# A change to a kernel

A Trainium2 kernel in Tile. Each change is traced through the code before it is run; then its result is given, and at the end why.

## The inputs

From the reference program:

~~~python
D_MODEL = 1024
BATCH = 1
SEQ = 256
DEPTH = 2
MIX_WIDTH = D_MODEL
POOL_WIDTH = D_MODEL // 2
POOL_WINDOWS = (2, 4, 8, 16)
POOL_GROUPS = len(POOL_WINDOWS)
POOL_GC = POOL_WIDTH // POOL_GROUPS
HEAD_DIM = 64
NSA_HEADS = (MIX_WIDTH - POOL_WIDTH) // HEAD_DIM
KV_GROUPS = 2
HEADS_PER_GROUP = NSA_HEADS // KV_GROUPS
N_BRANCH = 3
CMP_LEN = 32
CMP_STRIDE = 16
SEL_LEN = 64
SEL_TOPN = 16
WINDOW = 512
Q_BLOCK = 128
D_FF = 4 * D_MODEL
ROPE_THETA = 10000.0
EPS = 1e-6
NEG = -1e30
FORCED_SCORE = 1e4
Q_COLS = NSA_HEADS * HEAD_DIM
KV_COLS = KV_GROUPS * HEAD_DIM
GATE_COLS = NSA_HEADS * N_BRANCH
IN_COLS = POOL_WIDTH + Q_COLS + 2 * N_BRANCH * KV_COLS + GATE_COLS
kernel_name = "hybrid_pool_nsa_adaln_trunk"
_drawn_inputs = setup_inputs
def setup_inputs(seed: int = 0) -> dict:
    key = jax.random.key(seed)
    ks = jax.random.split(key, 20)
    f32 = jnp.float32
    L, D = DEPTH, D_MODEL
    nrm = lambda k, shape, s: jax.random.normal(k, shape, f32) * s
    return {
        "x": nrm(ks[0], (BATCH, SEQ, D), 1.0),
        "c": nrm(ks[1], (BATCH, D), 1.0),
        "w_mod": nrm(ks[2], (L, D, 6 * D), 0.5 * D ** -0.5),
        "b_mod": nrm(ks[3], (L, 6 * D), 0.01),
        "norm1": 1.0 + nrm(ks[4], (L, D), 0.05),
        "norm2": 1.0 + nrm(ks[5], (L, D), 0.05),
        "w_in": nrm(ks[6], (L, D, IN_COLS), D ** -0.5),
        "pool_w": nrm(ks[7], (L, POOL_GROUPS, POOL_GC, POOL_GC), POOL_GC ** -0.5),
        "pool_scale": 0.5 + nrm(ks[8], (L, POOL_WIDTH), 0.1),
        "q_norm": 1.0 + nrm(ks[9], (L, HEAD_DIM), 0.05),
        "k_norm": 1.0 + nrm(ks[10], (L, N_BRANCH, HEAD_DIM), 0.05),
        "cmp_pe": nrm(ks[11], (L, 2, CMP_LEN, HEAD_DIM), 0.5),
        "cmp_w1": nrm(ks[12], (L, 2, CMP_LEN * HEAD_DIM, HEAD_DIM), (CMP_LEN * HEAD_DIM) ** -0.5),
        "cmp_w2": nrm(ks[13], (L, 2, HEAD_DIM, HEAD_DIM), HEAD_DIM ** -0.5),
        "w_out": nrm(ks[14], (L, MIX_WIDTH, D), MIX_WIDTH ** -0.5),
        "w_ff1": nrm(ks[15], (L, D, D_FF), D ** -0.5),
        "w_ff2": nrm(ks[16], (L, D_FF, D), D_FF ** -0.5),
    }
def setup_inputs(seed=0):
    import zlib
    import numpy as np
    out = dict(_drawn_inputs(seed))
    spreads = {}
    factors = {'norm1': 6.2, 'q_norm': 8.0, 'k_norm': 8.0}
    for name, (base, spread) in spreads.items():
        noise = np.random.default_rng([zlib.crc32(name.encode()), seed]).standard_normal(out[name].shape)
        drawn = base * np.exp(spread * noise) if base else spread * noise
        out[name] = __import__('jax').numpy.asarray(drawn.astype(out[name].dtype))
    for name, factor in factors.items():
        out[name] = (out[name] * factor).astype(out[name].dtype)
    return out
~~~

## The kernel

This version passes the check below. Lines that stand in the diff are not repeated here, as marked.

~~~python
import math
from contextlib import ExitStack
import numpy as np
import concourse.bass as bass
import concourse.tile as tile
from concourse import mybir
from concourse._compat import with_exitstack
F32 = mybir.dt.float32
F32R = mybir.dt.float32r
BF16 = mybir.dt.bfloat16
AF = mybir.ActivationFunctionType
ALU = mybir.AluOpType
AX = mybir.AxisListType
L, D, S, P = 2, 1024, 256, 128
NT = S // P
KD = D // P
DFF = 4096
KF = DFF // P
# ... lines 19 to 29 stand in the diff
    return ap.bitcast(F32)
@with_exitstack
def trunk(ctx: ExitStack, tc: tile.TileContext, ins, out):
    nc = tc.nc
    V, A, G, T, SP = nc.vector, nc.scalar, nc.gpsimd, nc.tensor, nc.sync
    const = ctx.enter_context(tc.tile_pool(name="const", bufs=1))
    state = ctx.enter_context(tc.tile_pool(name="state", bufs=1))
    wraw = ctx.enter_context(tc.tile_pool(name="wraw", bufs=6))
    wsp = ctx.enter_context(tc.tile_pool(name="wsp", bufs=5))
    small = ctx.enter_context(tc.tile_pool(name="small", bufs=2))
    ps = ctx.enter_context(tc.tile_pool(name="ps", bufs=2, space=bass.MemoryType.PSUM))
    def bank(tag, bufs, name):
        return ps.tile([P, 512], F32, tag=tag, bufs=bufs, name=name)
    def acc_bank(name):
        return bank("acc", 2, name)
    def s_bank(name):
        return bank("s", 4, name)
    def t_bank(name):
        return bank("t", 2, name)
    ident = const.tile([P, P], F32, name="ident")
    SP.dma_start(ident, ins["ident"])
    ccol = const.tile([P, KD], F32, name="ccol")
    SP.dma_start(ccol, ins["c"])
    vec = const.tile([P, L, NV], F32, name="vec")
    SP.dma_start(vec, ins["vec"])
    xT = state.tile([P, KD, S], F32, name="xT")
    SP.dma_start(xT, ins["x"])
    ones = const.tile([P, 2], F32, name="ones")
    V.memset(ones, 1.0)
    mhalf = const.tile([P, 12], F32, name="mhalf")
    V.memset(mhalf, -0.5)
    ce = const.tile([P, KD], F32, name="ce")
    A.activation(ce, ccol, AF.Exp, scale=-1.0)
    V.tensor_scalar(ce, ce, 1.0, None, op0=ALU.add)
    V.reciprocal(ce, ce)
    V.tensor_mul(ce, ce, ccol)
    cb = const.tile([P, D], F32, name="cb")
    for h in range(2):
        pc = t_bank("pc")
        for k in range(4):
            T.matmul(pc[:, k * P:(k + 1) * P], ce[:, 4 * h + k:4 * h + k + 1].to_broadcast([P, P]), ident,
                     start=True, stop=True)
        A.copy(cb[:, h * 512:(h + 1) * 512], pc)
    mod = const.tile([P, L, 48], F32, name="mod")
    def mod_block(l, b):
        w = wraw.tile([P, NA], F32, tag="raw", name="wm")
        SP.dma_start(w[:, :D], ins["w_mod"][l, b])
        V.scalar_tensor_tensor(w[:, :D], w[:, :D], 1.0, cb, op0=ALU.mult, op1=ALU.mult,
                               accum_out=mod[:, l, b:b + 1])
# ... lines 79 to 86 stand in the diff
        hi = wsp.tile([P, NA], F32R, tag="hi", name="hi")
        lo = wsp.tile([P, NA], F32R, tag="lo", name="lo")
        A.copy(hi[:, :n], w[:, :n])
        V.tensor_tensor(lo[:, :n], w[:, :n], raw(hi[:, :n]), op=ALU.subtract)
        return hi[:, :n], lo[:, :n]
    def mm3(o, lhs, rhs, start, stop, **kw):
        T.matmul(o, lhs[0], rhs[0], start=start, stop=False, **kw)
        T.matmul(o, lhs[0], rhs[1], start=False, stop=False, **kw)
        T.matmul(o, lhs[1], rhs[0], start=False, stop=stop, **kw)
    def sumsq_chunk(acc, k):
        sq = small.tile([P, S], F32, tag="sq", name="sq")
        A.activation(sq, xT[:, k], AF.Square)
        if k == 0:
            G.tensor_copy(acc, sq)
        elif k < KD - 1:
            G.tensor_add(acc, acc, sq)
        return sq
    def rnorm(acc, sq):
        pss = t_bank("pss")
        for t in range(NT):
            ts = slice(t * P, (t + 1) * P)
            T.matmul(pss[:, 2 * t:2 * t + 2], acc[:, ts], ones, start=True, stop=False)
            T.matmul(pss[:, 2 * t:2 * t + 2], sq[:, ts], ones, start=False, stop=True)
        v = small.tile([P, 2], F32, tag="v", name="v")
        V.tensor_scalar(v, pss[:, 0:4:2], 1.0 / D, EPS, op0=ALU.mult, op1=ALU.add)
        r = small.tile([P, 2], F32, tag="r", name="r")
        G.tensor_tensor(r, v, mhalf[:, :2], op=ALU.pow)
        pr = t_bank("pr")
        for t in range(NT):
            T.matmul(pr[:, t * P:(t + 1) * P], r[:, t:t + 1].to_broadcast([P, P]), ident, start=True, stop=True)
# ... lines 117 to 134 stand in the diff
        sq = sumsq_chunk(acc0, k)
    rb = rnorm(acc0, sq)
    late = {}
    def late_consts():
# ... lines 139 to 145 stand in the diff
        late["identb"] = const.tile([P, P], BF16, name="identb")
# ... lines 147 to 176 stand in the diff
            ca = rp.tile([P, NT, 3, HD], F32, name="ca")
            sb = rp.tile([P, NT, 3, HD], F32, name="sb")
            for t in range(NT):
                for tab, src, go in ((ca, cosT, 0), (sb, sinT, 3)):
                    G.tensor_mul(tab[:, t], src[:, t], gain[:, l, go:go + 3])
            def by_type(a):
                return ((a[:, :8].unsqueeze(1), 0, 1, 8), (a[:, 8:].rearrange("p (y h) d -> p y h d", y=2), 1, 2, 2))
            def mul_tab(o, a, tab, c):
# ... lines 185 to 211 stand in the diff
                            sb[:, t], slice(32 * h, 32 * h + 32))
# ... lines 213 to 239 stand in the diff
            SP.dma_start(w2, ins["cmp_w2"][l])
# ... lines 241 to 250 stand in the diff
            for m in range(16):
                T.matmul(ph[:, :62], w1[:, m], tb[:, m], start=(m == 0), stop=(m == 15))
            cx = ap.tile([P, 30], F32, name="cx")
            for kv in range(2):
                hs = slice(kv * HD, (kv + 1) * HD)
                V.tensor_copy(cx[hs], ph[hs, 30 * kv:30 * kv + 30])
                V.tensor_scalar(cx[hs], cx[hs], ph[hs, 60 + kv:61 + kv], None, op0=ALU.add)
            cy = ap.tile([P, 30], F32, name="cy")
            A.activation(cy, cx, AF.Exp, scale=-1.0)
            V.tensor_scalar(cy, cy, 1.0, None, op0=ALU.add)
            V.reciprocal(cy, cy)
            V.tensor_mul(cy, cy, cx)
            pkv = t_bank("pkv")
            T.matmul(pkv[:30, :P], cy, w2, start=True, stop=True)
            kv_s = ap.tile([30, 2, HD], F32, name="kvs")
            V.tensor_copy(kv_s, pkv[:30, :P].rearrange("p (a d) -> p a d", a=2))
            kq = ap.tile([30, HD], F32, name="kq")
            kss = ap.tile([30, 1], F32, name="kss")
            A.activation(kq, kv_s[:, 0], AF.Square, accum_out=kss)
            V.tensor_scalar(kss, kss, 1.0 / HD, EPS, op0=ALU.mult, op1=ALU.add)
            krs = ap.tile([30, 1], F32, name="krs")
            G.tensor_tensor(krs, kss, mhalf[:30, :1], op=ALU.pow)
            ck = ap.tile([30, 2, HD], F32, name="ck")
            V.tensor_mul(ck, late["cmpc"], late["cmpg"][:, l])
            kn = ap.tile([30, HD], F32, name="kn")
            V.tensor_scalar(kn, kv_s[:, 0], krs, None, op0=ALU.mult)
            kr = ap.tile([30, HD], F32, name="kr")
            for h in range(2):
                V.tensor_mul(kr[:, 32 * h:32 * h + 32], kn[:, 32 - 32 * h:64 - 32 * h], ck[:, 1, 32 * h:32 * h + 32])
            V.tensor_mul(kn, kn, ck[:, 0])
            V.tensor_add(kn, kn, kr)
            kbd = ap.tile([30, 2, HD], F32, name="kbd")
            for g in range(2):
                V.tensor_scalar(kbd[:, g], kn, late["half"][:, g:g + 1], None, op0=ALU.mult)
            pkc = t_bank("pkc")
            T.transpose(pkc[:, :30], kbd.rearrange("p g d -> p (g d)"), ident[:30, :30])
            kcT = ap.tile([P, 30], F32, name="kcT")
            V.tensor_copy(kcT, pkc[:, :30])
            pv = t_bank("pv")
            T.matmul(pv[:120, :HD], late["rep"], kv_s[:, 1], start=True, stop=True)
            vrep = ap.tile([120, HD], F32, name="vrep")
            V.tensor_copy(vrep, pv[:120, :HD])
            bv = ap.tile([120, 8, HD], F32, name="bv")
            V.tensor_mul(bv, vrep.unsqueeze(1).to_broadcast([120, 8, HD]),
                         late["bmask"].unsqueeze(2).to_broadcast([120, 8, HD]))
            oc = []
            for t in range(NT):
                pc = t_bank("psc")
                for j in range(4):
                    T.matmul(pc[:, 30 * j:30 * j + 30], qT[:, j, t * P:(t + 1) * P], kcT, start=True, stop=True)
                sc = ab.tile([P, 8, NCMP], F32, tag="sc", name="sc")
                V.tensor_add(sc, pc[:, :120].rearrange("p (h n) -> p h n", n=NCMP),
                             late["cmask"][:, t, 0].unsqueeze(1).to_broadcast([P, 8, NCMP]))
                mx = ab.tile([P, 8], F32, tag="mx", name="mx")
                V.tensor_reduce(mx, sc, axis=AX.X, op=ALU.max)
                V.tensor_sub(sc, sc, mx.unsqueeze(2).to_broadcast([P, 8, NCMP]))
                A.activation(sc, sc, AF.Exp)
                sm = ab.tile([P, 8], F32, tag="sm", name="sm")
                V.tensor_reduce(sm, sc, axis=AX.X, op=ALU.add)
                V.reciprocal(sm, sm)
                V.tensor_mul(sm, sm, gate[:, t, 0:8])
                V.tensor_mul(sc, sc, sm.unsqueeze(2).to_broadcast([P, 8, NCMP]))
                V.tensor_mul(sc, sc, late["cmask"][:, t, 1].unsqueeze(1).to_broadcast([P, 8, NCMP]))
                pt = t_bank("pct")
                T.transpose(pt[:120, :P], sc.rearrange("p h n -> p (h n)"), ident)
                pT = ab.tile([120, P], F32, tag="pcT", name="pcT")
                V.tensor_copy(pT, pt[:120, :P])
                po = t_bank("poc")
                T.matmul(po, pT, bv.rearrange("p h d -> p (h d)"), start=True, stop=True)
                o = ap.tile([P, 512], F32, name=f"oc{t}")
                A.copy(o, po)
                oc.append(o)
            def attend(t):
                po = [s_bank(f"po{b}") for b in range(2)]
                nk = t + 1
                sums = ap.tile([P, 2, 8], F32, name=f"sums{t}")
                for j in range(4):
                    for g in range(2):
                        hd = 2 * j + g
                        gs = slice(g * HD, (g + 1) * HD)
                        sc = s_bank("sc")
                        n = nk * P
                        s3 = sc[:, :2 * n].rearrange("p (b k) -> p b k", b=2)
                        for kb in range(nk):
                            ks = slice(kb * P, (kb + 1) * P)
                            T.matmul(s3[:, :, ks], qT[gs, j, t * P:(t + 1) * P], kT[gs, :, ks],
                                     start=True, stop=kb < t)
                        T.matmul(s3[:, :, t * P:], late["identb"],
                                 late["diagb"].unsqueeze(1).to_broadcast([P, 2, P]), start=False, stop=True)
                        nm = ab.tile([P, 2], F32, tag="nm", bufs=3, name="nm")
                        V.tensor_reduce(nm, s3, axis=AX.X, op=ALU.max, negate=True)
                        p = ab.tile([P, 2, S], F32, tag="p", bufs=3, name="p")
                        for b in range(2):
                            A.activation(p[:, b, :n], s3[:, b], AF.Exp, bias=nm[:, b:b + 1],
                                         accum_out=sums[:, b, hd:hd + 1])
                        pt = t_bank("pt")
                        for b in range(2):
                            for kb in range(nk):
                                i = b * nk + kb
                                T.transpose(pt[:, i * P:(i + 1) * P], p[:, b, kb * P:(kb + 1) * P], ident)
                        pT = ab.tile([P, 4, P], F32, tag="pT", bufs=3, name="pT")
# ... lines 352 to 360 stand in the diff
                for b in range(2):
                    tmp = ab.tile([P, 8, HD], F32, tag="ot", name="ot")
                    V.tensor_mul(tmp, po[b].rearrange("p (h d) -> p h d", d=HD),
                                 co[:, b].unsqueeze(2).to_broadcast([P, 8, HD]))
                    V.tensor_add(oc[t], oc[t], tmp.rearrange("p h d -> p (h d)"))
                pt = t_bank("pot")
                for j in range(4):
# ... lines 368 to 404 stand in the diff
                    for n2 in range(2):
                        n = 2 * nb + n2
# ... lines 407 to 444 stand in the diff
                    hi, lo = load_split(ins["w_ff2"][l, n, b], D)
                    for k in range(8):
                        ws = slice(k * P, (k + 1) * P)
# ... lines 448 to 466 stand in the diff
    inv = f(10000.0) ** (-np.arange(half, dtype=f) * f(2.0) / f(HD))
    def rot(pos):
        ang = pos.astype(f)[:, None] * inv[None, :]
        c, s = np.cos(ang), np.sin(ang)
        return np.concatenate([c, c], 1).astype(f), np.concatenate([-s, s], 1).astype(f)
    c, s = rot(np.arange(S))
    scale = f(1.0 / math.sqrt(HD))
    by_tok = lambda a: np.ascontiguousarray(a.reshape(NT, P, *a.shape[1:]).swapaxes(0, 1))
    cos = by_tok(np.stack([c * scale, c, c], 1))
    sin = by_tok(np.stack([s * scale, s, s], 1))
    end = np.arange(NCMP) * 16 + 31
    cc, cs = rot(end)
    cmpc = np.tile(np.stack([cc, cs], 1), (2, 1, 1))
    vis = end[None, :] <= np.arange(S)[:, None]
    cmask = by_tok(np.stack([np.where(vis, 0, NEG), vis], 1).astype(f))
    diag = np.where(np.arange(P)[None, :] <= np.arange(P)[:, None], 0, NEG).astype(f)
    hf = np.zeros((30, 2), f)
    hf[:15, 0] = 1
    hf[15:, 1] = 1
# ... lines 486 to 492 stand in the diff
    i = {k: np.asarray(v) for k, v in i.items()}
    o = {}
    o["x"] = i["x"][0].T.reshape(KD, P, S).swapaxes(0, 1)
    o["c"] = i["c"][0].reshape(KD, P).T
    order = [1, 0, 2, 4, 3, 5]
    wm = i["w_mod"].reshape(L, D, 6, KD, P)[:, :, order]
    o["w_mod"] = wm.transpose(0, 2, 3, 4, 1).reshape(L, 48, P, D)
    bm = i["b_mod"].reshape(L, 6, KD, P)[:, order].reshape(L, 48, P)
    o["vec"] = np.concatenate([bm, i["norm1"].reshape(L, KD, P), i["norm2"].reshape(L, KD, P),
                               i["pool_scale"].reshape(L, 4, P)], 1).transpose(2, 0, 1)
    w = i["w_in"]
    u, q, kv, gt = w[..., :512], w[..., 512:1024], w[..., 1024:1792], w[..., 1792:]
    q = q.reshape(L, D, 2, 4, HD).swapaxes(2, 3).reshape(L, D, 512)
    kv = kv.reshape(L, D, 2, 3, P)
    gt = gt.reshape(L, D, 2, 4, 3).transpose(0, 1, 4, 3, 2).reshape(L, D, 24)
    o["w_a"] = np.concatenate([q, kv[:, :, 0, 1], kv[:, :, 0, 2], kv[:, :, 1, 1], kv[:, :, 1, 2], gt],
                              -1).reshape(L, KD, P, NA)
    wb = np.concatenate([u, kv[:, :, 0, 0], kv[:, :, 1, 0]], -1)
    o["w_b"] = wb.reshape(L, KD, P, 6, P).transpose(0, 3, 2, 1, 4).reshape(L, 6, P, D)
    o["pool_w"] = i["pool_w"].transpose(0, 2, 1, 3)
    sw = lambda a: np.concatenate([a[..., 32:], a[..., :32]], -1)
    g = np.concatenate([i["q_norm"][:, None], i["k_norm"][:, 1:]], 1)
    g = np.concatenate([g, sw(g)], 1)
    o["gain"] = np.broadcast_to(g[None], (P, L, 6, HD))
    kc = i["k_norm"][:, 0]
    o["cmpg"] = np.broadcast_to(np.stack([kc, sw(kc)], 1)[None], (30, L, 2, HD))
    w1 = i["cmp_w1"].reshape(L, 2, 16, P, HD)
    o["cmp_w1"] = w1.transpose(0, 3, 2, 1, 4).reshape(L, P, 16, P)
    w2 = np.zeros((L, 2, HD, 2, HD), i["cmp_w2"].dtype)
    for a in range(2):
        w2[:, a, :, a] = i["cmp_w2"][:, a]
    o["cmp_w2"] = w2.reshape(L, P, P)
    o["cmp_pe"] = i["cmp_pe"].reshape(L, 2, 16, P).transpose(0, 3, 2, 1)
    wo = i["w_out"]
    nsa = wo[:, 512:].reshape(L, 2, 4, HD, D).swapaxes(1, 2).reshape(L, 512, D)
    wo = np.concatenate([wo[:, :512], nsa], 1).reshape(L, 2, 4, P, 4, 2, P)
    o["w_out"] = wo.transpose(0, 1, 4, 3, 2, 5, 6).reshape(L, 2, 4, P, D)
    o["w_ff1"] = i["w_ff1"].reshape(L, KD, P, KF, P).transpose(0, 3, 2, 1, 4).reshape(L, KF, P, D)
    o["w_ff2"] = i["w_ff2"].reshape(L, 4, 8, P, KD, P).transpose(0, 4, 1, 3, 2, 5).reshape(L, KD, 4, P, D)
    return o
def kernel(**inputs):
    import concourse.bacc as _bacc
    from concourse.bass_utils import run_bass_kernel_spmd as _run
    nc = _bacc.Bacc("TRN2", target_bir_lowering=False, num_devices=1)
    arrays, args = {}, {}
    for name, a in {**_layout(inputs), **_tables()}.items():
        a = np.ascontiguousarray(a)
        arrays[f"in_{name}"] = a
        args[name] = nc.dram_tensor(f"in_{name}", a.shape, mybir.dt.from_np(a.dtype), kind="ExternalInput").ap()
    out = nc.dram_tensor("out_0", (P, KD, S), F32, kind="ExternalOutput").ap()
    with tile.TileContext(nc) as tc:
        trunk(tc, args, out)
    r = _run(nc, [arrays], core_ids=[0])
    got = r.results[0]["out_0"]
    return np.ascontiguousarray(np.asarray(got).transpose(2, 1, 0).reshape(1, S, D))
~~~

## The check

Each version is built for the chip and then run in the instruction-level simulator with its race detector on. The run must end, and the outputs must be finite and agree with the reference within bounds. A version can fail by a data race, a semaphore race, a deadlock, NaN or inf, wrong values, a read of memory that it has not written, or a refusal by the build. The simulator fills memory that was never written with NaN and refuses most reads of bytes that still belong to an earlier tile. Tile gives a tile its slot at its first write; tiles of one tag take their slots in the order in which the code first writes them, while other ready work may be reordered; a deadlock over slots is found when the kernel is built.

## Change 1, to the kernel above

~~~diff
--- before.py
+++ after.py
@@ -19,11 +19,12 @@
 HD = 64
 NCMP = 15
 NA = 1048
-AG = (350, 350, 348)
+AG = (512, 256, 280)
 EPS = 1e-6
 NEG = -1e30
 WINDOWS = (2, 4, 8, 16)
 PAD = 16
+EARLY_FF = 4
 NV = 48 + 8 + 8 + 4
 O_SC1, O_SH1, O_G1, O_SC2, O_SH2, O_G2 = 0, 8, 16, 24, 32, 40
 def raw(ap):
@@ -79,8 +80,9 @@
     def mod_bias(l, o, n):
         V.tensor_add(mod[:, l, o:o + n], mod[:, l, o:o + n], vec[:, l, o:o + n])
     def mod_scale(l, o, n, norm_o):
-        V.scalar_tensor_tensor(mod[:, l, o:o + n], mod[:, l, o:o + n], 1.0, vec[:, l, norm_o:norm_o + n],
-                               op0=ALU.add, op1=ALU.mult)
+        m = mod[:, l, o:o + n]
+        V.scalar_tensor_tensor(m, m, 1.0, vec[:, l, o:o + n], op0=ALU.add, op1=ALU.add)
+        V.tensor_mul(m, m, vec[:, l, norm_o:norm_o + n])
     def load_split(src, n):
         w = wraw.tile([P, NA], F32, tag="raw", name="w")
         SP.dma_start(w[:, :n], src)
@@ -117,18 +119,31 @@
         rb = small.tile([P, S], F32, tag="rb", name="rb")
         A.copy(rb, pr[:, :S])
         return rb
-    def modulate(l, rb, k, o_sc, o_sh):
-        t = small.tile([P, S], F32, tag="mt", name="mt")
-        V.tensor_mul(t, xT[:, k], rb)
-        f = small.tile([P, S], F32, tag="mf", name="mf")
-        V.tensor_scalar(f, t, mod[:, l, o_sc + k:o_sc + k + 1], mod[:, l, o_sh + k:o_sh + k + 1],
-                        op0=ALU.mult, op1=ALU.add)
-        A.copy(hT[0][:, k], f)
-        V.tensor_tensor(hT[1][:, k], f, raw(hT[0][:, k]), op=ALU.subtract)
-    hT = [state.tile([P, KD, S], F32R, name=f"h{i}") for i in range(2)]
-    yT = [state.tile([P, KD, S], F32R, name=f"y{i}") for i in range(2)]
-    def hpair(k, sl=slice(0, S)):
-        return hT[0][:, k, sl], hT[1][:, k, sl]
+    H0, H1 = ([state.tile([P, KD, S + 2], F32R, name=f"h{b}{i}") for i in range(2)] for b in range(2))
+    def pair(h, k, sl=slice(0, S)):
+        return h[0][:, k, sl], h[1][:, k, sl]
+    def modulate(h, l, rb, k, o_sc, o_sh, spare=False):
+        t = small.tile([P, S], F32, tag="mt", bufs=3, name="mt")
+        sc = mod[:, l, o_sc + k:o_sc + k + 1]
+        if spare:
+            G.tensor_mul(t, xT[:, k], rb)
+            A.activation(t, t, AF.Copy, scale=sc)
+        else:
+            V.scalar_tensor_tensor(t, xT[:, k], sc, rb, op0=ALU.mult, op1=ALU.mult)
+        sh = mod[:, l, o_sh + k:o_sh + k + 1]
+        hi, lo = pair(h, k)
+        A.activation(hi, t, AF.Identity, bias=sh)
+        V.scalar_tensor_tensor(lo, t, sh, raw(hi), op0=ALU.add, op1=ALU.subtract)
+    def scaled(h, l, k, o_sc):
+        sc = mod[:, l, o_sc + k:o_sc + k + 1]
+        hi, lo = pair(h, k)
+        A.activation(hi, xT[:, k], AF.Copy, scale=sc)
+        V.scalar_tensor_tensor(lo, xT[:, k], sc, raw(hi), op0=ALU.mult, op1=ALU.subtract)
+    def shift_cols(h, l, o_sh):
+        sh = mod[:, l, o_sh:o_sh + KD].unsqueeze(2).to_broadcast([P, KD, 2])
+        hi, lo = h[0][:, :, S:], h[1][:, :, S:]
+        V.tensor_copy(hi, sh)
+        V.tensor_tensor(lo, sh, raw(hi), op=ALU.subtract)
     acc0 = state.tile([P, S], F32, name="accq")
     sq = None
     for k in range(KD):
@@ -139,7 +154,7 @@
         for n, shape in (("cos", [P, NT, 3, HD]), ("sin", [P, NT, 3, HD]), ("gain", [P, L, 6, HD]),
                          ("cmpc", [30, 2, HD]), ("cmpg", [30, L, 2, HD]), ("cmask", [P, NT, 2, NCMP]),
                          ("diag", [P, P]), ("half", [30, 2]), ("rep", [30, 120]), ("bmask", [120, 8]),
-                         ("icount", [P, 4, S])):
+                         ("icount", [P, 4, PAD])):
             t = const.tile(shape, F32, name=n)
             SP.dma_start(t, ins[n])
             late[n] = t
@@ -147,30 +162,57 @@
         V.tensor_copy(late["identb"], ident)
         late["diagb"] = const.tile([P, P], BF16, name="diagb")
         V.tensor_copy(late["diagb"], late["diag"])
+    def project(h, l, n, cols):
+        hi, lo = load_split(ins["w_b"][l, n], D)
+        acc = acc_bank("pb")
+        for k in range(KD):
+            ws = slice(k * P, (k + 1) * P)
+            mm3(acc[:, :cols], (hi[:, ws], lo[:, ws]), pair(h, k, slice(0, cols)), k == 0, k == KD - 1)
+        return acc
+    def norm_late(src, rb, o):
+        t = small.tile([P, S], F32, tag="mt", bufs=3, name="nl")
+        V.tensor_mul(t, src[:, :S], rb)
+        A.activation(o, t, AF.Identity, bias=src[:, S:S + 1])
     for l in range(L):
+        first = l == 0
+        att = ExitStack()
+        ap = att.enter_context(tc.tile_pool(name=f"att{l}", bufs=1))
+        u = ap.tile([P, 4, PAD + S], F32, name="u")
+        G.memset(u[:, :, :PAD], 0.0)
+        kvT = ap.tile([P, 2, S], F32, name="kvT")
+        early = []
+        if not first:
+            rb = rnorm(acc0, sq)
+            for n, o in ((4, kvT[:, 0]), (5, kvT[:, 1]), (3, u[:, 3, PAD:])):
+                acc = project(H0, l, n, S + 2)
+                r0 = ap.tile([P, S + 2], F32, name=f"early{n}")
+                A.copy(r0, acc[:, :S + 2])
+                early.append((r0, o))
+            for k in range(KD):
+                modulate(H1, l, rb, k, O_SC1, O_SH1)
+            for r0, o in early:
+                norm_late(r0, rb, o)
         pa = {}
         for t in range(NT):
             for g in range(3):
                 pa[t, g] = s_bank("pa") if 3 * t + g < 4 else acc_bank("pa")
         for k in range(KD):
-            if l == 0:
+            if first:
                 mod_block(l, O_SC1 + k)
+                mod_scale(l, O_SC1 + k, 1, 48 + k)
                 mod_block(l, O_SH1 + k)
-                mod_bias(l, O_SC1 + k, 1)
                 mod_bias(l, O_SH1 + k, 1)
-                mod_scale(l, O_SC1 + k, 1, 48 + k)
-            modulate(l, rb, k, O_SC1, O_SH1)
+                modulate(H1, l, rb, k, O_SC1, O_SH1, spare=True)
             hi, lo = load_split(ins["w_a"][l, k], NA)
             for t in range(NT):
                 c0 = 0
                 for g, n in enumerate(AG):
-                    mm3(pa[t, g][:, :n], hpair(k, slice(t * P, (t + 1) * P)),
+                    mm3(pa[t, g][:, :n], pair(H1, k, slice(t * P, (t + 1) * P)),
                         (hi[:, c0:c0 + n], lo[:, c0:c0 + n]), k == 0, k == KD - 1)
                     c0 += n
-        if l == 0:
+        if first:
             late_consts()
-        with ExitStack() as att:
-            ap = att.enter_context(tc.tile_pool(name=f"att{l}", bufs=1))
+        with att:
             cosT, sinT, gain = late["cos"], late["sin"], late["gain"]
             rope = ExitStack()
             rp = rope.enter_context(tc.tile_pool(name=f"rope{l}", bufs=1))
@@ -185,27 +227,24 @@
                 for (oo, t0, ny, nh), (aa, *_) in zip(by_type(o), by_type(a)):
                     tt = tab[:, t0:t0 + ny, c].unsqueeze(2)
                     V.tensor_mul(oo, aa, tt.to_broadcast([P, ny, nh, tt.shape[-1]]))
-            qkv, qT, kT = [], None, None
             qT = ap.tile([P, 4, S], F32, name="qT")
             kT = ap.tile([P, 2, S], F32, name="kT")
             gate = ap.tile([P, NT, 24], F32, name="gate")
+            vs = []
+            heads = lambda a: a.rearrange("p (h d) -> p h d", d=HD)
             for t in range(NT):
-                x = ap.tile([P, NA], F32, name=f"qkv{t}")
-                qkv.append(x)
-                c0 = 0
-                for g, n in enumerate(AG):
-                    A.copy(x[:, c0:c0 + n], pa[t, g][:, :n])
-                    c0 += n
-                sq = rp.tile([P, 768], F32, tag="w0", bufs=2, name="sqk")
-                A.activation(sq, x[:, :768], AF.Square)
+                pq, pk, pv = (pa[t, g] for g in range(3))
+                sq = rp.tile([P, 12, HD], F32, tag="w0", bufs=2, name="sqk")
+                A.activation(sq[:, :8], heads(pq), AF.Square)
+                A.activation(sq[:, 8:], heads(pk[:, :256]), AF.Square)
                 ss = rp.tile([P, 12], F32, tag="ss", bufs=2, name="ss")
-                V.tensor_reduce(ss, sq.rearrange("p (h d) -> p h d", d=HD), axis=AX.X, op=ALU.add)
+                V.tensor_reduce(ss, sq, axis=AX.X, op=ALU.add)
                 V.tensor_scalar(ss, ss, 1.0 / HD, EPS, op0=ALU.mult, op1=ALU.add)
                 rs = rp.tile([P, 12], F32, tag="rs", bufs=2, name="rs")
                 G.tensor_tensor(rs, ss, mhalf, op=ALU.pow)
                 n1 = rp.tile([P, 12, HD], F32, tag="w1", bufs=2, name="n1")
-                V.tensor_mul(n1, x[:, :768].rearrange("p (h d) -> p h d", d=HD),
-                             rs.unsqueeze(2).to_broadcast([P, 12, HD]))
+                V.tensor_mul(n1[:, :8], heads(pq), rs[:, :8].unsqueeze(2).to_broadcast([P, 8, HD]))
+                V.tensor_mul(n1[:, 8:], heads(pk[:, :256]), rs[:, 8:].unsqueeze(2).to_broadcast([P, 4, HD]))
                 n2 = rp.tile([P, 12, HD], F32, tag="w0", bufs=2, name="n2")
                 for h in range(2):
                     mul_tab(n2[:, :, 32 * h:32 * h + 32], n1[:, :, 32 - 32 * h:64 - 32 * h],
@@ -213,27 +252,23 @@
                 mul_tab(n1, n1, ca[:, t], slice(0, HD))
                 V.tensor_add(n1, n1, n2)
                 nf = n1.rearrange("p h d -> p (h d)")
-                pq = t_bank("pq")
+                tq = t_bank("tq")
                 for j in range(4):
-                    T.transpose(pq[:, j * P:(j + 1) * P], nf[:, j * P:(j + 1) * P], ident)
-                V.tensor_copy(qT[:, :, t * P:(t + 1) * P], pq.rearrange("p (j s) -> p j s", j=4))
-                pk = t_bank("pk")
+                    T.transpose(tq[:, j * P:(j + 1) * P], nf[:, j * P:(j + 1) * P], ident)
+                A.copy(qT[:, :, t * P:(t + 1) * P], tq.rearrange("p (j s) -> p j s", j=4))
+                tk = t_bank("tk")
                 for j in range(2):
-                    T.transpose(pk[:, j * P:(j + 1) * P], nf[:, (4 + j) * P:(5 + j) * P], ident)
-                V.tensor_copy(kT[:, :, t * P:(t + 1) * P], pk[:, :256].rearrange("p (j s) -> p j s", j=2))
+                    T.transpose(tk[:, j * P:(j + 1) * P], nf[:, (4 + j) * P:(5 + j) * P], ident)
+                A.copy(kT[:, :, t * P:(t + 1) * P], tk[:, :256].rearrange("p (j s) -> p j s", j=2))
+                v = ap.tile([P, 256], F32, name=f"v{t}")
+                A.copy(v, pv[:, :256])
+                vs.append(v)
                 ge = rp.tile([P, 24], F32, tag="ge", bufs=2, name="ge")
-                A.activation(ge, x[:, 1024:1048], AF.Exp, scale=-1.0)
+                A.activation(ge, pv[:, 256:280], AF.Exp, scale=-1.0)
                 V.tensor_scalar(ge, ge, 1.0, None, op0=ALU.add)
                 V.reciprocal(gate[:, t], ge)
             rope.close()
             ab = att.enter_context(tc.tile_pool(name=f"atb{l}", bufs=2))
-            def proj_b(n):
-                hi, lo = load_split(ins["w_b"][l, n], D)
-                acc = acc_bank("pb")
-                for k in range(KD):
-                    ws = slice(k * P, (k + 1) * P)
-                    mm3(acc[:, :S], (hi[:, ws], lo[:, ws]), hpair(k), k == 0, k == KD - 1)
-                return acc
             w1 = ap.tile([P, 16, P], F32, name="w1")
             SP.dma_start(w1, ins["cmp_w1"][l])
             w2 = ap.tile([P, P], F32, name="w2")
@@ -241,10 +276,11 @@
             tb = ap.tile([P, 16, 62], F32, name="tb")
             SP.dma_start(tb[:, :, 60:62], ins["cmp_pe"][l])
             for kv in range(2):
-                acc = proj_b(4 + kv)
+                if first:
+                    A.copy(kvT[:, kv], project(H1, l, 4 + kv, S)[:, :S])
                 for g in range(2):
                     for par in range(2):
-                        src = acc[g * HD:(g + 1) * HD, par:par + 1]
+                        src = kvT[g * HD:(g + 1) * HD, kv, par:par + 1]
                         src = bass.AP(tensor=src.tensor, offset=src.offset, ap=[src.ap[0], [2, 16], [16, NCMP]])
                         A.copy(tb[par * HD:(par + 1) * HD, :, 30 * kv + 15 * g:30 * kv + 15 * g + 15], src)
             ph = t_bank("ph")
@@ -352,9 +388,9 @@
                         A.copy(pT[:, :2 * nk].rearrange("p a q -> p (a q)"), pt[:, :2 * n])
                         for b in range(2):
                             for kb in range(nk):
-                                v0 = 768 + P * b + HD * g
+                                v0 = P * b + HD * g
                                 T.matmul(po[b][:, hd * HD:(hd + 1) * HD], pT[:, b * nk + kb],
-                                         qkv[kb][:, v0:v0 + HD], start=(kb == 0), stop=(kb == nk - 1))
+                                         vs[kb][:, v0:v0 + HD], start=(kb == 0), stop=(kb == nk - 1))
                 co = ab.tile([P, 2, 8], F32, tag="co", name="co")
                 V.reciprocal(co, sums)
                 V.tensor_mul(co, co, gate[:, t, 8:24].rearrange("p (b h) -> p b h", b=2))
@@ -368,37 +404,43 @@
                     T.transpose(pt[:, j * P:(j + 1) * P], oc[t][:, j * P:(j + 1) * P], ident)
                 p3 = pt.rearrange("p (j s) -> p j s", j=4)
                 ts = slice(t * P, (t + 1) * P)
-                A.copy(yT[0][:, 4:8, ts], p3)
-                V.tensor_tensor(yT[1][:, 4:8, ts], p3, raw(yT[0][:, 4:8, ts]), op=ALU.subtract)
+                A.copy(H0[0][:, 4:8, ts], p3)
+                V.tensor_tensor(H0[1][:, 4:8, ts], p3, raw(H0[0][:, 4:8, ts]), op=ALU.subtract)
             attend(0)
-            for k in range(KD):
-                mod_block(l, O_G1 + k) if l == 0 else None
+            if first:
+                for k in range(KD):
+                    mod_block(l, O_G1 + k)
+                mod_bias(l, O_G1, KD)
             attend(1)
             pw = ap.tile([P, 4, P], F32, name="pw")
             SP.dma_start(pw, ins["pool_w"][l])
-            u = ap.tile([P, 4, PAD + S], F32, name="u")
-            G.memset(u[:, :, :PAD], 0.0)
-            for g in range(4):
-                acc = proj_b(g)
-                A.copy(u[:, g, PAD:], acc[:, :S])
-            w = [ap.tile([P, 4, PAD + S], F32, name=f"win{i}") for i in range(2)]
-            src, n = u, PAD + S
-            for lev in range(4):
-                d = 1 << lev
-                dst = w[lev % 2]
-                lo_c = 2 * d - 1
-                G.tensor_add(dst[:, lev:, lo_c:], src[:, lev:, lo_c:], src[:, lev:, lo_c - d:n - d])
-                pooled = dst[:, lev, PAD:]
-                G.tensor_mul(pooled, pooled, late["icount"][:, lev])
-                G.tensor_sub(pooled, pooled, u[:, lev, PAD:])
+            for g in (3, 2, 1, 0):
+                ug = u[:, g]
+                if first or g < 3:
+                    A.copy(ug[:, PAD:], project(H1, l, g, S)[:, :S])
+                src = ug
+                for lev in range(g + 1):
+                    d = 1 << lev
+                    dst = ap.tile([P, PAD + S], F32, tag=f"win{lev % 2}", bufs=2, name="win")
+                    lo_c = 2 * d - 1
+                    G.tensor_add(dst[:, lo_c:], src[:, lo_c:], src[:, lo_c - d:PAD + S - d])
+                    src = dst
+                pooled = src[:, PAD:]
+                G.tensor_mul(pooled[:, :PAD], pooled[:, :PAD], late["icount"][:, g])
+                G.tensor_sub(pooled[:, :PAD], pooled[:, :PAD], ug[:, PAD:2 * PAD])
+                V.scalar_tensor_tensor(pooled[:, PAD:], pooled[:, PAD:], 1.0 / WINDOWS[g], ug[:, 2 * PAD:],
+                                       op0=ALU.mult, op1=ALU.subtract)
                 acc = acc_bank("py")
-                T.matmul(acc[:, :S], pw[:, lev], pooled, start=True, stop=True)
-                psc = vec[:, l, 64 + lev:65 + lev]
-                A.activation(yT[0][:, lev], acc[:, :S], AF.Copy, scale=psc)
-                V.scalar_tensor_tensor(yT[1][:, lev], acc[:, :S], psc, raw(yT[0][:, lev]),
-                                       op0=ALU.mult, op1=ALU.subtract)
-                src = dst
-            mod_bias(l, O_G1, 8)
+                T.matmul(acc[:, :S], pw[:, g], pooled, start=True, stop=True)
+                psc = vec[:, l, 64 + g:65 + g]
+                hi, lo = pair(H0, g)
+                A.activation(hi, acc[:, :S], AF.Copy, scale=psc)
+                V.scalar_tensor_tensor(lo, acc[:, :S], psc, raw(hi), op0=ALU.mult, op1=ALU.subtract)
+            if first:
+                for k in range(16):
+                    mod_block(l, O_SC2 + k)
+                mod_scale(l, O_SC2, KD, 56)
+                mod_bias(l, O_SH2, KD)
             for half in range(2):
                 for nb in range(4):
                     hi, lo = load_split(ins["w_out"][l, half, nb], D)
@@ -407,38 +449,49 @@
                         acc = acc_bank("pout")
                         for k in range(4):
                             ws = slice((k * 2 + n2) * P, (k * 2 + n2 + 1) * P)
-                            mm3(acc[:, :S], (hi[:, ws], lo[:, ws]),
-                                (yT[0][:, 4 * half + k], yT[1][:, 4 * half + k]), k == 0, k == 3)
+                            mm3(acc[:, :S], (hi[:, ws], lo[:, ws]), pair(H0, 4 * half + k), k == 0, k == 3)
                         V.scalar_tensor_tensor(xT[:, n], acc[:, :S], mod[:, l, O_G1 + n:O_G1 + n + 1], xT[:, n],
                                                op0=ALU.mult, op1=ALU.add)
                         if half:
+                            scaled(H1, l, n, O_SC2)
                             sq = sumsq_chunk(acc0, n)
-            if l == 0:
-                for k in range(16):
-                    mod_block(l, O_SC2 + k)
-            mod_bias(l, O_SC2, 16)
-            mod_scale(l, O_SC2, 8, 56)
+            shift_cols(H1, l, O_SH2)
         with ExitStack() as ff:
             fp = ff.enter_context(tc.tile_pool(name=f"ff{l}", bufs=1))
             fb = ff.enter_context(tc.tile_pool(name=f"fb{l}", bufs=2))
             aT = [fp.tile([P, KF, S], F32R, name=f"a{i}") for i in range(2)]
             rb = rnorm(acc0, sq)
             for k in range(KD):
-                modulate(l, rb, k, O_SC2, O_SH2)
+                modulate(H0, l, rb, k, O_SC2, O_SH2)
             for f in range(KF):
                 hi, lo = load_split(ins["w_ff1"][l, f], D)
                 acc = acc_bank("pf")
+                cols = S + 2 if f < EARLY_FF else S
                 for k in range(KD):
                     ws = slice(k * P, (k + 1) * P)
-                    mm3(acc[:, :S], (hi[:, ws], lo[:, ws]), hpair(k), k == 0, k == KD - 1)
-                r = fb.tile([P, S], F32, tag="r", name="r")
-                A.activation(r, acc[:, :S], AF.Relu)
+                    mm3(acc[:, :cols], (hi[:, ws], lo[:, ws]), pair(H1 if f < EARLY_FF else H0, k, slice(0, cols)),
+                        k == 0, k == KD - 1)
+                r = fb.tile([P, S], F32, tag="r", bufs=3, name="r")
+                if f < EARLY_FF:
+                    b = fb.tile([P, 1], F32, tag="b", name="b")
+                    V.tensor_copy(b, acc[:, S:S + 1])
+                    V.tensor_mul(r, acc[:, :S], rb)
+                    A.activation(r, r, AF.Relu, bias=b)
+                else:
+                    A.activation(r, acc[:, :S], AF.Relu)
                 V.tensor_mul(r, r, r)
                 A.copy(aT[0][:, f], r)
                 V.tensor_tensor(aT[1][:, f], r, raw(aT[0][:, f]), op=ALU.subtract)
-                if f % 4 == 3:
+                if first and f % 4 == 3:
                     mod_block(l, O_G2 + f // 4)
-            mod_bias(l, O_G2, 8)
+                if l + 1 < L and f % 2 == 0:
+                    mod_block(l + 1, f // 2)
+            if first:
+                mod_bias(l, O_G2, KD)
+            if l + 1 < L:
+                mod_scale(l + 1, O_SC1, KD, 48)
+                mod_bias(l + 1, O_SH1, KD)
+                shift_cols(H0, l + 1, O_SH1)
             for n in range(KD):
                 acc = acc_bank("pg")
                 for b in range(4):
@@ -448,19 +501,19 @@
                         f = 8 * b + k
                         mm3(acc[:, :S], (hi[:, ws], lo[:, ws]), (aT[0][:, f], aT[1][:, f]), f == 0, f == KF - 1)
                     if l + 1 < L:
-                        mod_block(l + 1, 4 * n + b)
+                        mod_block(l + 1, 16 + 4 * n + b)
                 V.scalar_tensor_tensor(xT[:, n], acc[:, :S], mod[:, l, O_G2 + n:O_G2 + n + 1], xT[:, n],
                                        op0=ALU.mult, op1=ALU.add)
                 if l + 1 < L:
+                    scaled(H0, l + 1, n, O_SC1)
                     sq = sumsq_chunk(acc0, n)
                 else:
                     SP.dma_start(out[:, n], xT[:, n])
             if l + 1 < L:
-                for b in range(32, 40):
-                    mod_block(l + 1, b)
-                mod_bias(l + 1, O_SC1, 16)
-                mod_scale(l + 1, O_SC1, 8, 48)
-                rb = rnorm(acc0, sq)
+                mod_bias(l + 1, O_G1, KD)
+                mod_scale(l + 1, O_SC2, KD, 56)
+                mod_bias(l + 1, O_SH2, KD)
+                mod_bias(l + 1, O_G2, KD)
 def _tables():
     f = np.float32
     half = HD // 2
@@ -486,7 +539,7 @@
     rep = np.tile(np.eye(30, dtype=f), (1, 4))
     bmask = np.kron(np.eye(8, dtype=f), np.ones((15, 1), f))
     cnt = np.minimum(np.arange(S)[None, :] + 1, np.array(WINDOWS)[:, None]).astype(f)
-    icount = np.broadcast_to((f(1) / cnt)[None], (P, 4, S))
+    icount = np.broadcast_to((f(1) / cnt[:, :PAD])[None], (P, 4, PAD))
     return dict(cos=cos, sin=sin, cmpc=cmpc, cmask=cmask, diag=diag, half=hf, rep=rep, bmask=bmask,
                 icount=icount, ident=np.eye(P, dtype=f))
 def _layout(i):
~~~

### Trace

1. Hunks in order.
- Constants: `AG` becomes (512, 256, 280); `EARLY_FF = 4`.
- `mod_scale`: adds the bias itself, then multiplies by the norm gain; touches `mod` and `vec`.
- `hT`/`yT` become `H0`/`H1`, f32r pairs of [P, 8, 258]; `modulate` is rewritten; `scaled` and `shift_cols` are new; `mt` gets 3 slots and `mf` goes.
- `icount` shrinks to [P, 4, 16].
- `project` and `norm_late` are new; the `att` pool opens at the head of each layer; `u`, `kvT` and the `early` tiles live there.
- Projection A: layer 1 modulates into `H1` before the `pa` loop.
- Rope part: reads `pa` banks directly; `v{t}` replaces `qkv{t}`.
- Compression reads `kvT` instead of PSUM.
- Pooling: one window chain per group, tags `win0`/`win1` with 2 slots.
- `w_out`: adds `scaled(H1...)`. The feed-forward runs four early blocks from `H1`. The `mod` blocks of layer 1 move.
- `_tables`: `icount` is cut to `PAD`.

2. Column split. 512+256+280 = 1048 = `NA`. `w_a` is q 512, two k blocks 256, two v blocks 256, gates 24. So `pq` is q, `pk[:, :256]` is k, `pv[:, :256]` is v, and `pv[:, 256:280]` is gates. Each group fits a 512-column bank. The value index `v0 = P * b + HD * g` is the old one less 768, and `vs[kb]` is filled by `A.copy(v, pv[:, :256])`. The offsets agree.

3. Banks. `pa` uses `s_bank` for (0,0), (0,1), (0,2), (1,0) and `acc_bank` for (1,1), (1,2): 4 of 4 and 2 of 2 slots. Does layer 1's early `project` deadlock with these? Its three acc tiles are first written earlier and each is drained by `A.copy(r0, acc[:, :S + 2])`, which waits on nothing in `pa`. In layer 0 the `kv` projections come after `pa` in code; the readers of (1,1) and (1,2) are the rope lines, which need only `t_bank` and `rp` tiles. No cycle.

4. Rope operands. `V.tensor_mul(n1[:, :8], heads(pq), rs[...])` has one PSUM tensor and one SBUF tensor. The PSUM page limits VectorE to one PSUM tensor input, which is kept. ScalarE's `Square` and VectorE's multiply read the same bank, but Tile serializes two engines in a bank of one tensor. `sq` is [P,12,64]; its two parts cover heads 0..7 and 8..11 before `tensor_reduce` reads it. Pool's operands, such as `ss`, `rs` and `mhalf`, are all in SBUF.

5. `mod_scale`: (m+1)+`vec[o]`, times `vec[norm_o]`. The old pair gave (m+bias+1)*norm, so values agree, provided no `mod_bias` is applied to the same columns. Layer 0 SC1: only `mod_scale`. SC2: only `mod_scale(l, O_SC2, KD, 56)`. SH1, G1, SH2 and G2 each get one `mod_bias` in layer 0. Layer 1: `mod_scale` SC1, bias SH1 after the ff1 loop; bias G1, scale SC2, bias SH2 and G2 after ff2. No column is missed or doubled.

6. Are all 48 layer-1 blocks made before use? During ff1, f = 0, 2, ..., 30 gives blocks 0..15. During ff2, `16 + 4 * n + b` runs from 16 (n=0, b=0) through 35 (n=4, b=3) to 47. `scaled(H0, 1, n, O_SC1)` and `shift_cols(H0, 1, O_SH1)` need 0..15, which are finished after ff1. In layer 0, G2 is block 40+f//4 at f = 3, 7, ..., 31, eight blocks, biased after the loop and before ff2 uses it.

7. Deferred norm algebra. h = x*sc*rb + sh, with rb per token. W'h = rb*(W'(x*sc)) + W'sh. `scaled` fills columns 0..255 with x*sc, and `shift_cols` fills 256..257 with sh. `project(H0, l, n, S + 2)` yields both; `norm_late` multiplies by `rb` and adds column 256 as `bias`. The feed-forward version gives Relu(acc*rb + b). Both match the direct form. Each row is 258 wide, so 258 columns stay within the row and within one bank.

8. First writers of those columns. `H1` columns 256.. are written by `shift_cols(H1, l, O_SH2)` before ff1 blocks 0..3 read them, in both layers. `H0` columns 256.. are written in layer 0 after the ff1 loop, and read, apart from `shift_cols` itself, only by layer 1's early projections. In layer 0 `project(H1, l, n, S)` reads 256 columns only. Nothing reads unwritten columns.

9. Reuse of `H0` and `H1`. `H0` serves as mixer output, ff1 input, then layer 1's scaled x. `scaled(H0...)` follows ff1's reads in code, and layer 1's `attend` writes to `H0[:, 4:8]` follow the early reads. `H1` is overwritten by `scaled` only after the pool projections. Layer 1's `modulate(H1...)` follows ff1. Tile tracks these write-after-read pairs.

10. Hi/lo splits. `hi` comes from ScalarE as f32r, and `lo` on VectorE recomputes the same fp32 expression minus `raw(hi)`. `Copy` with a `[P,1]` scale has the form already used for `psc`; `Identity` with a `[P,1]` bias is the affine the ScalarE page gives. In `shift_cols` the shape [P,8,2] matches `h[0][:, :, S:]`. In the spare path Pool reads `xT` and `rb`, both SBUF, and scaling on ScalarE gives the same product to rounding.

11. Early order in layer 1. `rb = rnorm(acc0, sq)` takes `sq` from the last `sumsq_chunk` of ff2, so the name is right there; the rope `sq` was already replaced by the `w_out` loop. Block 3 is the u group 3 and blocks 4, 5 are the compression k and v in `w_b`. The pool loop skips projection only for g=3 when not first, so `u[:, 3, PAD:]` has exactly one writer per layer. `mt` has three slots and each tile is drained by its own reader.

12. `kvT` gather. Start `par` plus 2*15 + 16*14 = 254, so the largest column is 255, inside the 256-wide `kv` row. Partitions come from dim 0 only, as the SBUF page demands. Closed.

13. Pool windows. g=3: d=1 writes from 1; d=2 reads from 1, writes from 3; d=4 reads from 3; d=8 reads from 7, writes from 15. Each read starts where the previous level began writing. `pooled` starts at 16. Counts vary only for tokens 0..14, so the first 16 use `icount` and the other 240 use `1.0 / WINDOWS[g]`; `ug[:, 2 * PAD:]` is also 240 wide. g=0 takes one level. Slots: g=3 uses two tiles of each tag; g=2 then reuses the oldest, whose only readers are earlier adds. No cycle.

14. Space. Feed-forward, bytes per partition: const about 15,456; state 42,240; wraw 25,152; wsp 41,920; small 7,296; ff 65,536+3,072+64. Total about 200,736, under about 208 KiB and below the older total, since `icount` and `mf` shrank. The attention phase: about 132,000 plus 46,200 plus 18,700, also under.

15. Pool scoping. `att` is entered before `with att:`, which closes it once at the end; `rope` closes before `ab` opens. `late_consts` adds tiles to the already open `const` after `att` opens, as it did after the other pools opened. The unprinted parts of Tile could matter for that, but nothing printed objects.

16. Forecast. No fault found. The riskiest new access is the early projection's read of `H0` columns 256..257; it closes on `shift_cols(H0, l + 1, O_SH1)`, placed after `mod_bias(l + 1, O_SH1, KD)`. The version should pass; residual risk lies in an unstated builder rule for the 258-wide f32r rows.

Verdict before the run: it passes the check (chance of passing: 84 in 100).

### Result

The version passed the check.

## Why change 1 passed

A near version read memory that it had not written, or went out of bounds:

~~~text
RuntimeError: Attempt to read data for sbuf tensor mod_103 (id: 14) accessed memory that's partially uninitialized
~~~

From that version to this one:

~~~diff
--- before.py
+++ after.py
@@ -485,5 +485,5 @@
                 if first and f % 4 == 3:
                     mod_block(l, O_G2 + f // 4)
-                elif l + 1 < L and f % 2:
+                if l + 1 < L and f % 2 == 0:
                     mod_block(l + 1, f // 2)
             if first:
~~~

The place where the near version broke is the moved modulation work for layer 1. Right after the ff1 loop, `mod_scale(l + 1, O_SC1, KD, 48)` and `mod_bias(l + 1, O_SH1, KD)` read `mod` columns 0 to 15 of layer 1. `shift_cols(H0, l + 1, O_SH1)` and `scaled(H0, l + 1, n, O_SC1)` then use the results.

The line that keeps this right is the independent `if l + 1 < L and f % 2 == 0:` with `mod_block(l + 1, f // 2)`. For f = 0, 2, ..., 30 it gives blocks 0 to 15, once each. Blocks 16 to 47 follow in ff2 through `16 + 4 * n + b`.

The near version used `elif l + 1 < L and f % 2:`. In layer 0 the branch `first and f % 4 == 3` takes half of the odd trips, so the `elif` runs only for f = 1, 5, ..., 29. Those give blocks 0, 2, ..., 14, and the odd blocks up to 15 are never made. The message names `mod_103` as partially uninitialized; it does not name the reader, which is likely the first vector instruction of that `mod_scale`, reading columns 0 to 7.

The deciding rule is the checker's: it refuses most reads of bytes never written, this vector read of `mod` among them. The message shows it enforced, and the code gives the count.

On a chip. No chip run of this version is shown, and a pass in the simulator leaves that open.

The trace in hindsight. The forecast was right. Step 6 decided it: it enumerated f = 0, 2, ..., 30 into blocks 0 to 15, ran ff2 from 16 to 47, and named the readers after ff1, which is the coverage the near version lacked. Two details are wrong, though neither changes the outcome. Step 3 says that the rope lines need only `t_bank` and `rp` tiles, but they also write `ap` tiles such as `v` and `gate`, each with a slot of its own. Step 10 says that `hi` comes from ScalarE, but in `shift_cols` it comes from VectorE, by `V.tensor_copy(hi, sh)`. Recounted: 1048 columns, the gather's last column 255, the 240-wide pooling tail and the 200,736-byte total all hold.

Step 16 ranked the `H0` columns 256 and 257 as riskiest, and those columns depend on the blocks that step 6 counted. Its doubt about 258-wide f32r rows, and the one in step 15 about adding to `const` after `att` opens, rested on unseen builder behaviour; the pass settles both for this build and simulator.

To carry over. When work on separate columns is spread over the trips of another loop, list the indices that each branch really produces, counting trips that an earlier `if` takes away from an `elif`, and compare them with the columns the next reader covers.
